# A change to a kernel

A Trainium2 kernel in raw Bass. Each change is traced through the code before it is run; then its result is given, and at the end why.

## The inputs

From the reference program:

~~~python
D_MODEL = 1024
BATCH = 1
SEQ = 256
DEPTH = 2
GRID_W = 64
CTX_LEN = 256
D_FF = ((8 * D_MODEL // 3 + 255) // 256) * 256
HALF_STEP = 0.5
N_MOD = 9
RMS_EPS = 1e-6
NEG_INF = -1e30
CONV_CH = D_MODEL // 4
CONV_K = 3
POOL_CH = D_MODEL // 4
POOL_WINDOWS = (2, 4, 8, 16)
POOL_GROUP = POOL_CH // 4
NA_HEAD_DIM = 64
NA_CH = D_MODEL // 2
NA_HEADS = NA_CH // NA_HEAD_DIM
NA_KH_MAX = 8
NA_KW = 16
NA_QC = 16
NA_KB = NA_QC + NA_KW - 1
D_MIX = CONV_CH + POOL_CH + NA_CH
OFF_B = CONV_CH
OFF_C = 2 * CONV_CH
OFF_P = 3 * CONV_CH
OFF_Q = 3 * CONV_CH + POOL_CH
OFF_K = OFF_Q + NA_CH
OFF_V = OFF_K + NA_CH
D_IN = OFF_V + NA_CH
HEAD_DIM = 64
SWA_Q_HEADS = 8
SWA_KV_HEADS = 2
SWA_WINDOW = 128
SB_HEADS = 8
SB_Q_BLOCK = 128
MOBA_HEADS = 8
MOBA_BLOCK = 256
MOBA_TOPK = 3
MOBA_Q_CHUNK = 16
BRANCH_WIDTH = 512
N_BRANCHES = 3
D_FF_2 = 2816
CONV_WIDTH = 3
ROPE_THETA = 10000.0
D_IN_2 = sum(IN_SIZES)
_drawn_inputs = setup_inputs
def setup_inputs(seed=0):
    out = dict(first_inputs(seed))
    for name, value in second_inputs(seed + 1).items():
        if name != "x":
            out[name + "_2"] = value
    return out
def setup_inputs(seed=0):
    import zlib
    import numpy as np
    out = dict(_drawn_inputs(seed))
    spreads = {}
    factors = {'b_mod': 2.696,
     'norm_g': 3.592,
     'rpb': 8.0,
     'norm_mix_2': 3.762,
     'sinks_2': 7.261,
     'norm_ffn_2': 2.798,
     'conv_b_2': 5.707,
     'norm_final_2': 2.822}
    for name, (base, spread) in spreads.items():
        noise = np.random.default_rng([zlib.crc32(name.encode()), seed]).standard_normal(out[name].shape)
        drawn = base * np.exp(spread * noise) if base else spread * noise
        out[name] = __import__('jax').numpy.asarray(drawn.astype(out[name].dtype))
    for name, factor in factors.items():
        out[name] = (out[name] * factor).astype(out[name].dtype)
    return out
~~~

## The kernel

This version passes the check below. Parts that the changes do not touch are left out, as marked.

~~~python
import concourse.bass as bass
from concourse import mybir
from contextlib import ExitStack
import numpy as np
F32 = mybir.dt.float32
F32R = mybir.dt.float32r
ALU = mybir.AluOpType
ACT = mybir.ActivationFunctionType
AX = mybir.AxisListType
P = 128
D = 1024
KD = D // P
S = 256
DEPTH = 2
# ... lines 15 to 28 left out
Y_ORDER = (4, 5, 6, 0, 1, 2, 3, 7)
Y_JOINT = 3
SLOTS = 4
AHEAD = 3
ROLL = 15 * 31
QUAD = 512
START_QUADS = 4
FINAL_TURNS = {4: (0,), 5: (1,), 6: (2, 3), 7: (4,)}
FINAL_LATE = (5, 6)
LAYER_QUADS = 9 * D // QUAD
# ... lines 39 to 78 left out
        self.kind, self.n, self.k, self.width, self.source, self.start = kind, n, k, width, source, start
# ... lines 80 to 83 left out
def build_program(nc, x, c, ctx, c_ctx, w_mod, b_mod, norm_g, ffn_w_in, ffn_w_out, w_in, conv_w, pool_w,
                  pool_scale, rpb, w_out, final_g, norm_mix_2, w_in_2, b_gate_2, sinks_2, w_branch_2,
                  w_out_2, norm_ffn_2, w_up_2, conv_w_2, conv_b_2, w_down_2, norm_final_2, consts, out):
    K = 1024
# ... lines 88 to 101 left out
    X = fixed("X", [P, KD, 512], F32, region["x"])
    H_both = fixed("H_both", [P, 2, KD, 512], F32R, region["h"])
    H_hi, H_lo = H_both[:, 0, :, :], H_both[:, 1, :, :]
    G_both = fixed("G_both", [P, 2, 8, 512], F32R, region["g"])
    G_hi, G_lo = G_both[:, 0, :, :], G_both[:, 1, :, :]
    U = fixed("U", [P, N_IN, 512], F32, region["g"])
# ... lines 108 to 112 left out
    tokens_in = fixed("tokens_in", [P, 4, D], F32, region["g"])
# ... lines 114 to 116 left out
    mod_rows = fixed("mod_rows", [P, QUAD], F32, region["mod"] + 4 * K)
# ... lines 118 to 138 left out
    w_hi = fixed("w_hi", [P, SLOTS, 1024], F32R, region["hi"])
    w_lo = fixed("w_lo", [P, SLOTS, 1024], F32R, region["lo"])
# ... lines 141 to 154 left out
    ones = small("ones", [P, P])
# ... lines 156 to 208 left out
    ident, rot, tri = table("ident"), table("rot"), table("tri")
    psum = nc.alloc_psum_tensor("psum", [P, 8, 512], F32)
    bank = [psum[:, b, :] for b in range(8)]
# ... lines 212 to 227 left out
    hi_done = sem("hi_done")
    lo_done = sem("lo_done")
    acc_done = sem("acc_done")
    acc_free = sem("acc_free")
    quad_in = [sem("quad_in0"), sem("quad_in1")]
    piece_in = [sem(f"piece_in{p}") for p in range(2 * START_QUADS)]
# ... lines 234 to 239 left out
    quad_rows = sem("quad_rows")
# ... lines 241 to 243 left out
    quad_summed = sem("quad_summed")
# ... lines 245 to 260 left out
    rstd_spread = sem("rstd_spread")
# ... lines 262 to 270 left out
    h_hi_done = sem("h_hi_done")
    h_lo_done = sem("h_lo_done")
# ... lines 273 to 302 left out
    c_ready = sem("c_ready")
# ... lines 304 to 334 left out
        if kind in ("glu", "conv_glu"):
# ... lines 336 to 342 left out
        before = [p for what, p in plan if what == "gemm"][-1:]
# ... lines 344 to 374 left out
        nm = dict(kind=kind, r=n_norm[0], h0=splits[0], a0=affines[0], x0=raws[0], rs0=rs_count[0],
                  sq0=sets["sq"], add0=sets["add"], set0=sets["set"], root0=sets["root"], half0=sets["half"], **more)
# ... lines 377 to 432 left out
    for layer in range(DEPTH):
        last = layer == DEPTH - 1
# ... lines 435 to 530 left out
        for pair in range(4):
# ... lines 532 to 568 left out
        for pair in range(4):
# ... lines 570 to 585 left out
    for kind, ph in plan:
# ... lines 587 to 638 left out
    for kind, ph in plan:
# ... lines 640 to 673 left out
    def quad_weights(q0, i, half):
        if isinstance(i, int):
            layer, col = (q0 + i) // LAYER_QUADS, (q0 + i) % LAYER_QUADS * QUAD
        else:
            layer = (q0 + 1) // LAYER_QUADS
            col = (q0 - layer * LAYER_QUADS) * QUAD + i * QUAD
# ... lines 680 to 710 left out
    def at_least(eng, semaphore, value):
        if isinstance(value, int) and value <= 0:
            return
        eng.wait_ge(semaphore, value)
# ... lines 715 to 718 left out
        if ph.kind in ("glu",) or (m == "h" and ph.more.get("dst") == "U"):
# ... lines 720 to 730 left out
    def _(sp):
# ... lines 732 to 735 left out
        def sp_tokens():
            for tb in range(4):
                src = (x if tb < 2 else ctx).rearrange("b (t p) d -> p (b t) d", p=P)
                sp.dma_start(tokens_in[:, tb:tb + 1, :], src[:, tb % 2:tb % 2 + 1, :]).then_inc(s_tok[tb], 16)
            w1 = ffn_w_in[0, 0].rearrange("(k p) (h c) -> p k h c", p=P, h=2)
            for j in range(START_QUADS):
                for p in (2 * j, 2 * j + 1):
                    at_least(sp, quad_pe, p - 5)
                    col = (D if p % 2 == 0 else 0) + 2 * P * j
                    sp.dma_start(piece_buf[p % 6][:, :, :], kpc(w_mod[0])[:, :, col:col + 2 * P]).then_inc(piece_in[p], 16)
# ... lines 746 to 755 left out
        def load_quad(q0, i):
            for half in range(2):
                if isinstance(i, int) and q0 + i == START_QUADS:
                    sp.wait_ge(quad_pe, 2 * START_QUADS - 1 + half)
                else:
                    sp.wait_ge(quad_step, 16 * (q0 - START_QUADS) - 8 + 8 * half + 16 * i)
                sp.dma_start(quad_ring[half][:, :, :], quad_weights(q0, i, half)).then_inc(quad_in[half], 16)
        for kind, ph in plan:
# ... lines 764 to 791 left out
    def _(act):
        def split_ahead(ph, u, i):
# ... lines 794 to 799 left out
            act.activation(w_hi[:, slot, :], raw[:, slot, :], ACT.Copy).then_inc(hi_done, 1)
# ... lines 801 to 806 left out
        ins.then_inc(c_ready, 1)
# ... lines 808 to 814 left out
        def first_split(t):
            if t < SLOTS:
                act.wait_ge(first_in[t], 16)
            act.wait_ge(raw_in[t % SLOTS], 16 * (t // SLOTS + 1))
            at_least(act, slot_free, t - 3)
            act.activation(w_hi[:, t % SLOTS, :], raw[:, t % SLOTS, :], ACT.Copy).then_inc(hi_done, 1)
        def square(r, k, src, gain=None):
# ... lines 822 to 831 left out
        def square_half(nm, s, k):
# ... lines 833 to 838 left out
            act.activation(sq[:, k % 2, s * S:s * S + S], X[:, k, s * S:s * S + S], ACT.Square).then_inc(sq_done, 1)
# ... lines 840 to 843 left out
        def high_half(nm, s, k):
            seg = nm["seg"]
            act.wait_ge(n_mul, nm["a0"] + KD * s + k + 1)
            act.activation(H_hi[:, k, s * S:s * S + S], nm["tile"][:, k, :], ACT.Identity,
                           bias=modv[:, seg, 0, k, s:s + 1]).then_inc(h_hi_done, 1)
# ... lines 849 to 872 left out
        def act_gemm(ph):
            k = ph.kind
            squares = k == "residual" and ph.more["stats"]
            def square_after(f):
                act.wait_ge(acc_free, ph.start + f + 1)
                src = X[:, f, 0:ph.width] if ph.more["seg"] is not None else X2[:, f, :]
                nm = ph.more.get("raw_split")
                if "ends" in ph.more:
                    square(ph.more["norm_next"], f, src)
                    act.activation(T2[:, f, :], src, ACT.Copy, scale=vec("norm_final", f)).then_inc(final_gain, 1)
                    return
                square(ph.more["norm_next"], f, src, vec("final_g", f) if nm and nm["kind"] == "double" else None)
                if nm:
                    if nm["kind"] == "double":
                        act.wait_ge(gain_done, 1)
                    act.activation(XG_hi[:, f, :], src, ACT.Copy, scale=gain_of(nm, f)).then_inc(xg_hi, 1)
# ... lines 889 to 891 left out
            def step(i, first, last, n_units=ph.stride):
                for u in range(n_units):
# ... lines 894 to 903 left out
                    if k == "glu" and ph.two:
# ... lines 905 to 909 left out
                        act.wait_ge(acc_done, t + 1)
# ... lines 911 to 918 left out
                    elif k == "glu":
                        step_end = ph.start + ph.stride * (i + 1)
                        if v < 2:
                            act.wait_ge(acc_done, t + 1)
# ... lines 923 to 928 left out
                    elif k == "conv_glu":
# ... lines 930 to 940 left out
                        else:
                            act.wait_ge(acc_done, t + 1)
# ... lines 943 to 953 left out
            def merged_hi(u):
# ... lines 955 to 957 left out
                ins.then_inc(h_hi_done, 2)
# ... lines 959 to 1000 left out
        def act_norm(nm):
# ... lines 1002 to 1015 left out
            if nm["kind"] == "first":
                for k in range(KD):
# ... lines 1018 to 1020 left out
                    act.activation(H_hi[:, k, :], T1[:, k, :], ACT.Copy).then_inc(h_hi_done, 1)
# ... lines 1022 to 1024 left out
            elif nm["kind"] == "mod":
                seg = nm["seg"]
                for k in range(KD):
                    act.wait_ge(n_mul, nm["a0"] + k + 1)
                    act.activation(H_hi[:, k, 0:S], T1[:, k, 0:S], ACT.Identity, bias=modv[:, seg, 0, k, 0:1]) \
                       .then_inc(h_hi_done, 1)
            elif nm["kind"] in ("plain", "double"):
                for k in range(KD):
                    act.wait_ge(n_mul, nm["a0"] + k + 1)
                    act.activation(H2_hi[:, k, :], T2[:, k, :], ACT.Copy).then_inc(h_hi_done, 1)
# ... lines 1035 to 1049 left out
        def act_unit(at_, q, part, parts, split=True):
# ... lines 1051 to 1053 left out
            if part == parts - 1:
                f = ph.more["tiles"][q]
                width = ph.more["widths"][q]
                src = bank[q % 2][:, 0:width]
                act.wait_ge(acc_done, ph.start + q + 1)
                if at_["block"] == 1:
                    act.activation(U[:, f, 0:width], src, ACT.Copy).then_inc(acc_free, 1)
                elif f < N_QKV:
                    act.activation(U2[:, f, :], src, ACT.Copy).then_inc(acc_free, 1)
# ... lines 1063 to 1065 left out
        def act_scores(j):
            n, c0, what = j["n"], j["c0"], j["what"]
            act.wait_ge(max_done, n + 1)
            at_least(act, pt_done, n - 1)
# ... lines 1070 to 1086 left out
        def act_turn(j):
# ... lines 1088 to 1090 left out
            at_least(act, pv_done, j["free_t"])
# ... lines 1092 to 1098 left out
        def act_sb_log(z):
            j = z["pair"]
            act.wait_ge(sb_log, z["log0"] + 8 + j)
            act.activation(sb_e[j][:, :, :], sb_e[j][:, :, :], ACT.Ln, bias=ones[:, 0:1]).then_inc(sb_log, 1)
# ... lines 1103 to 1110 left out
        def act_attend(at_):
            split, turned = set(), set()
            for what, arg in at_["items"]:
                if what == "unit":
                    act_unit(at_, *arg, split=arg[0] not in split)
                elif what == "scores":
# ... lines 1117 to 1120 left out
                    if arg["what"] == "swa" and arg["pair"] > 0:
                        last = at_["jobs"][arg["pair"] - 1]
                        act_turn(last)
                        turned.add(last["n"])
# ... lines 1125 to 1140 left out
        for kind, ph in plan:
# ... lines 1142 to 1152 left out
    def _(dve):
        def split_ahead(ph, u, i):
# ... lines 1155 to 1158 left out
            dve.wait_ge(hi_done, t + 1)
            dve.tensor_tensor(w_lo[:, slot, :], raw[:, slot, :], w_hi[:, slot, :].bitcast(F32),
                              ALU.subtract).then_inc(lo_done, 1)
# ... lines 1162 to 1165 left out
        def dve_tokens():
            for q in range(8):
                tb, h = q // 2, q % 2
                dve.wait_ge(init_t, q + 2)
                dve.tensor_copy(X[:, 4 * h:4 * h + 4, tb * P:tb * P + P], bank[q % 4].rearrange("p (f t) -> p f t", t=P)) \
# ... lines 1171 to 1174 left out
            dve.wait_ge(init_t, 11)
            dve.tensor_copy(vecs[:, 2 * P:n_rows], bank[7][:, 0:n_rows - 2 * P]).then_inc(init_copy, 1)
        def dve_gains():
            dve.wait_ge(init_copy, 10)
            dve.tensor_tensor(gain2[:, :], vec("final_g", 0, KD), vec("norm_mix", 0, KD), ALU.mult).then_inc(gain_done, 1)
        def piece_rows(p):
            a = p % 2
            dve.wait_ge(quad_pe, p + 1)
            at_least(dve, quad_turned, p - 1)
# ... lines 1184 to 1190 stand in the diff
            n = 16 * (q - START_QUADS)
            for k in (2 * u, 2 * u + 1):
                if k % 4 == 0:
                    dve.wait_ge(quad_in[k // 4], 16 * (q - START_QUADS + 1))
                if k == 0:
                    at_least(dve, quad_folded, 3 * (q - START_QUADS) - 2)
                w = quad_ring[k // 4][:, k % 4, :]
                for s in range(2):
                    if k == 0:
# ... lines 1200 to 1205 left out
        def quad_reduce(q):
            n = q - START_QUADS
            dve.wait_ge(quad_step, 16 * n + 16)
            dve.tensor_reduce(quad_cols[:, 0, :], quad_acc[:, :, :].rearrange("p s (b c) -> p (s b) c", c=32), AX.X, ALU.add,
                              apply_transpose=True).then_inc(quad_folded, 1)
        def quad_fold(q):
            n = 3 * (q - START_QUADS)
            dve.wait_ge(quad_folded, n + 1)
            dve.wait_ge(quad_summed, q + START_QUADS)
# ... lines 1215 to 1219 left out
            dve.wait_ge(quad_moved, q - START_QUADS + 1)
# ... lines 1221 to 1225 left out
            ins.then_inc(quad_summed, 1)
        def first_split(t):
            dve.wait_ge(hi_done, t + 1)
            dve.tensor_tensor(w_lo[:, t % SLOTS, :], raw[:, t % SLOTS, :], w_hi[:, t % SLOTS, :].bitcast(F32),
                              ALU.subtract).then_inc(lo_done, 1)
# ... lines 1231 to 1237 left out
        def pair_scale(j):
            dst = modv[:, 0, 1, 2 * j:2 * j + 2, :]
            dve.wait_ge(quad_summed, 2 * j + 1)
            mod_stepped(dve.tensor_tensor(dst, dst, spread_vec("b_mod", KD + 2 * j), ALU.add))
            mod_stepped(dve.scalar_tensor_tensor(dst, dst, 1.0, spread_vec("norm_g", 2 * j), ALU.add, ALU.mult))
        def pair_shift(j):
            dst = modv[:, 0, 0, 2 * j:2 * j + 2, :]
            ready = mod_ready if j == START_QUADS - 1 else pair_ready
            dve.wait_ge(quad_summed, 2 * j + 2)
# ... lines 1247 to 1261 stand in the diff
                    dve.wait_ge(n_mul, nm["a0"] + k + 1)
                    for s in range(2):
                        cols = slice(s * S, s * S + S)
                        ins = dve.tensor_scalar(T1[:, k, cols], T1[:, k, cols], modv[:, 0, 1, k, s:s + 1],
                                                modv[:, 0, 0, k, s:s + 1], ALU.mult, ALU.add)
                    ins.then_inc(first_t, 1)
                first_split(j)
# ... lines 1269 to 1278 stand in the diff
            n = (a1 - a0) * KD
            dst = modv[:, seg, a0:a1, :, :].rearrange("p a k s -> p (a k) s")
            dve.wait_ge(quad_summed, 6 * seg + 2 * a1 + START_QUADS)
            for s in range(2):
                ins = dve.tensor_tensor(dst[:, :, s], dst[:, :, s], vec("b_mod", layer * 72 + i * 24 + a0 * KD, n), ALU.add)
            if part == "scale" or i != 1:
                mod_steps[0] += 1
                ins.then_inc(mod_step, 1)
                dve.wait_ge(mod_step, mod_steps[0])
# ... lines 1288 to 1296 left out
        def spread_raw(ph, u):
            nm = ph.more["raw_first"]
            o = bank[(ph.start + u) % 4][:, 0:S]
            dve.wait_ge(acc_done, ph.start + u + 1)
            dve.tensor_tensor(o, o, spread_copy[:, :], ALU.mult).then_inc(rs_done, 1)
        def raw_low(ph, f):
            nm = ph.more["raw_split"]
            src = X[:, f, 0:S] if nm["kind"] == "double" else X2[:, f, :]
# ... lines 1305 to 1307 left out
            dve.scalar_tensor_tensor(XG_lo[:, f, :], src, gain_of(nm, f), XG_hi[:, f, :].bitcast(F32), ALU.mult, ALU.subtract) \
               .then_inc(xg_lo, 1)
        def evict_half(ph, nm, s, u):
# ... lines 1311 to 1314 left out
            else:
                dve.wait_ge(acc_done, ph.start + f + 1)
            dve.scalar_tensor_tensor(X[:, f, cols], o[:, cols], modv[:, ph.more["seg"], 2, f, s:s + 1], X[:, f, cols],
                                     ALU.mult, ALU.add).then_inc(half_free if s == 0 else acc_free, 1)
        def diag_half(nm, s):
# ... lines 1320 to 1323 left out
            for tb in (2 * s, 2 * s + 1):
                ins = dve.tensor_scalar(rstd_diag[:, tb, :], ident, rstd_tok[:, tb:tb + 1], None, ALU.mult)
            ins.then_inc(diag_done, 1)
        def scale_half(nm, s, k):
            seg = nm["seg"]
            if k == 0:
                dve.wait_ge(rstd_spread, nm["set0"] + s + 1)
                dve.wait_ge(mod_ready, 2 * seg + 1)
            if s == 1:
                dve.wait_ge(h_lo_done, nm["h0"] + k + 1)
            dve.scalar_tensor_tensor(nm["tile"][:, k, :], X[:, k, s * S:s * S + S], modv[:, seg, 1, k, s:s + 1], STATS[s][:, 0:S],
                                     ALU.mult, ALU.mult).then_inc(n_mul, 1)
        def low_half(nm, s, k):
            cols = slice(s * S, s * S + S)
            dve.wait_ge(h_hi_done, nm["h0"] + KD * s + k + 1)
            dve.scalar_tensor_tensor(H_lo[:, k, cols], nm["tile"][:, k, :], modv[:, nm["seg"], 0, k, s:s + 1],
                                     H_hi[:, k, cols].bitcast(F32), ALU.add, ALU.subtract).then_inc(h_lo_done, 1)
# ... lines 1341 to 1365 left out
        def scaled_store(ph, u):
            t = ph.start + u
            dve.wait_ge(acc_done, t + 1)
            dve.tensor_scalar(U[:, ph.more["f0"] + u, 0:ph.width], bank[t % 4][:, 0:ph.width], SCALE, None, ALU.mult) \
               .then_inc(acc_free, 1)
        def scaled_raw(ph, u):
            t = ph.start + u
            dve.wait_ge(acc_done, t + 1)
            dve.tensor_tensor(U2[:, ph.more["f0"] + u, :], bank[t % 4][:, 0:S], spread_copy[:, :], ALU.mult).then_inc(acc_free, 1)
        def dve_gemm(ph):
# ... lines 1376 to 1385 left out
            def step(i, first, last, n_units=ph.stride):
# ... lines 1387 to 1389 left out
                for u in range(n_units):
# ... lines 1391 to 1410 left out
                    elif k == "glu":
                        if v >= 2:
                            g = ph.g0 + 2 * i + v - 2
                            dve.wait_ge(acc_done, t + 1)
# ... lines 1415 to 1438 left out
                    elif k == "residual":
                        f = 4 * i + u
                        dve.wait_ge(acc_done, t + 1)
# ... lines 1442 to 1444 left out
                        elif ph.two:
                            dve.scalar_tensor_tensor(X[:, f, 0:S], bank[b][:, S:2 * S], modv[:, ph.more["seg"], 2, f, 0:1],
                                                     X[:, f, 0:S], ALU.mult, ALU.add).then_inc(parts_added, 1)
# ... lines 1448 to 1462 left out
                    elif k == "store":
                        f = ph.more["f0"] + 4 * i + u
                        dst = U if ph.more["dst"] == "U" else U2
                        dve.wait_ge(acc_done, t + 1)
# ... lines 1467 to 1472 left out
                    elif k == "branch":
# ... lines 1474 to 1477 left out
                        dve.wait_ge(acc_done, t + 1)
# ... lines 1479 to 1521 left out
        def dve_norm(nm):
# ... lines 1523 to 1544 left out
            dve.wait_ge(rstd_spread, nm["set0"] + 1)
            if kind == "mod":
                dve.wait_ge(mod_ready, 2 * nm["seg"] + 1)
                seg = nm["seg"]
                for k in range(KD + 2):
# ... lines 1550 to 1552 left out
                    if k >= 2:
                        dve.wait_ge(h_hi_done, nm["h0"] + k - 1)
                        dve.scalar_tensor_tensor(H_lo[:, k - 2, 0:S], T1[:, k - 2, 0:S], modv[:, seg, 0, k - 2, 0:1],
                                                 H_hi[:, k - 2, 0:S].bitcast(F32), ALU.add, ALU.subtract).then_inc(h_lo_done, 1)
            else:
                dve.tensor_copy(spread_copy[:, :], spread_of(nm)).then_inc(rs_copied, 1)
                for k in range(KD):
# ... lines 1560 to 1567 left out
                    src = X[:, k, 0:S] if kind == "double" else X2[:, k, :]
                    dve.scalar_tensor_tensor(T2[:, k, :], src, gain_of(nm, k), spread_of(nm), ALU.mult, ALU.mult).then_inc(n_mul, 1)
# ... lines 1570 to 1597 left out
        def dve_pooled(mx):
            w = mx["streams"] * S
            dve.wait_ge(mix_act, mx["act0"] + 2 + 2 * mx["streams"])
            src = U[:, 6:8, 0:w]
            dve.tensor_copy(U_r[:, 16:18, 0:w], src).then_inc(mix_split, 1)
            dve.wait_ge(mix_split, 2 * mx["layer"] + 1)
            dve.tensor_tensor(U_r[:, 18:20, 0:w], src, U_r[:, 16:18, 0:w].bitcast(F32), ALU.subtract).then_inc(mix_split, 1)
# ... lines 1605 to 1637 left out
        def dve_scores(at_, j):
            n, c0, what, pair = j["n"], j["c0"], j["what"], j["pair"]
            dve.wait_ge(sc_done, n + 1)
            if what == "near":
# ... lines 1642 to 1649 left out
                dve.tensor_reduce(neg_max[:, c0:c0 + 2], score2, AX.X, ALU.max, negate=True).then_inc(max_done, 1)
# ... lines 1651 to 1693 left out
        def dve_split_out(j, hi, lo):
            src = out_cols(j)
            dve.wait_ge(pv_done, j["pv"])
            dve.tensor_copy(hi, src).then_inc(o_step, 1)
            dve.wait_ge(o_step, j["out"])
            dve.tensor_tensor(lo, src, hi.bitcast(F32), ALU.subtract).then_inc(o_done, 1)
# ... lines 1700 to 1709 left out
            dve.scalar_tensor_tensor(sb_z[:, z["pair"], :, :], score2[:, :, 0:384], SCALE, mask, ALU.mult, ALU.add) \
# ... lines 1711 to 1761 left out
        for kind, ph in plan:
# ... lines 1763 to 1777 left out
    def _(pool):
# ... lines 1779 to 1791 left out
        def bias_load(layer):
            for b in range(2):
                for h in range(8):
                    src = bass.AP(tensor=rpb.tensor, offset=rpb[layer, h].offset + (5 - b) * 31 - 48,
                                  ap=[[1, 64], [31, 6], [1, 64]])
                    pool.dma_start(bias_t[64 * b:64 * b + 64, h, :, :], src).then_inc(s_bias, 16)
# ... lines 1798 to 1821 left out
        def pool_gemm(ph):
            k, width = ph.kind, ph.width
            if k in ("glu", "conv_glu"):
                hi, lo = (G_hi, G_lo) if k == "glu" else (G2_hi, G2_lo)
                def step(i, first, last):
# ... lines 1827 to 1838 left out
            elif k == "branch":
                for u in range(4):
                    for e in range(2):
                        f = 2 * u + e
                        pool.wait_ge(h_hi_done, ph.h0 + 2 * u + 2)
                        pool.tensor_tensor(H2_lo[:, f, :], merged[:, f, :], H2_hi[:, f, :].bitcast(F32),
                                           ALU.subtract).then_inc(h_lo_done, 1)
        def pool_mixers(mx):
# ... lines 1847 to 1854 left out
            for s in range(streams):
# ... lines 1856 to 1860 left out
                src, dst = pool_a, pool_b
                for g, (left, right, lo_, hi_) in enumerate(((1, 0, 1, 280), (1, 1, 2, 279), (2, 2, 4, 277), (4, 4, 8, 272))):
                    step(pool.tensor_tensor(dst[:, :, lo_:hi_], src[:, :, lo_ - left:hi_ - left],
                                           src[:, :, lo_ + right:hi_ + right], ALU.add))
# ... lines 1865 to 1867 left out
                    src, dst = dst, src
# ... lines 1869 to 1875 left out
        def pool_norm(nm):
# ... lines 1877 to 1881 left out
            elif kind in ("plain", "double"):
                for k in range(KD):
                    pool.wait_ge(h_hi_done, nm["h0"] + k + 1)
                    pool.tensor_tensor(H2_lo[:, k, :], T2[:, k, :], H2_hi[:, k, :].bitcast(F32), ALU.subtract).then_inc(h_lo_done, 1)
        for kind, ph in plan:
# ... lines 1887 to 1904 left out
    def _(pe):
        def pe_vectors(tile):
            pe.transpose(bank[6 + tile][:, 0:P], rows_in[:, tile, :], ident).then_inc(init_t, 1)
        def pe_late_vectors():
            pe.wait_ge(s_rows_late, 16 * (len(late_pieces) - ACT_PIECES))
            pe.wait_ge(quad_summed, 2 * START_QUADS)
            for tile in range(2, n_row_tiles):
                used, col = min(P, n_rows - tile * P), (tile - 2) * P
                ins = pe.transpose(bank[7][:, col:col + used], rows_in[0:used, tile, :], ident[0:used, 0:used])
            ins.then_inc(init_t, 1)
        def pe_tokens():
            for q in range(8):
# ... lines 1917 to 1919 left out
                    pe.wait_ge(init_copy, q - 2)
                for f in range(4):
                    ins = pe.transpose(bank[q % 4][:, f * P:f * P + P], tokens_in[:, tb, (4 * h + f) * P:(4 * h + f) * P + P], ident)
                ins.then_inc(init_t, 1)
            pe.wait_ge(s_rows, 16 * ACT_PIECES)
            pe_vectors(1)
        pe.wait_ge(s_ident, 16)
        pe.wait_ge(memset_done, 3)
        pe.wait_ge(s_rows_first, 16 * first_pieces)
# ... lines 1929 to 1935 stand in the diff
                    k = 4 * half + j
                    ins = pe.matmul(bank[5 + a][32 * j:32 * j + 32, 0:2 * P], c_pad[:, k, :], piece_buf[p % 6][:, k, :],
# ... lines 1938 to 1987 stand in the diff
            return product(o[:, 0:ph.width], slot, k, xh, xl, start, stop)
        def two_part(ph, b, k):
            both = H_both if ph.kind == "glu" else G_both if ph.more["seg"] is not None else G2_both
            wh, wl = (w[:, b, k * P:k * P + P] for w in (w_hi, w_lo))
            if k == 0:
                pe.matmul(bank[b][:, :], wh, both[:, :, k, 0:S], start=True, stop=False)
                return pe.matmul(bank[b][:, 0:S], wl, both[:, 0, k, 0:S], start=False, stop=False)
            pe.matmul(bank[b][:, 0:S], wl, both[:, 0, k, 0:S], start=False, stop=False)
            return pe.matmul(bank[b][:, :], wh, both[:, :, k, 0:S], start=False, stop=k == ph.k - 1)
        def product(o, slot, k, xh, xl, start, stop):
            wh, wl = (w[:, slot, k * P:k * P + P] for w in (w_hi, w_lo))
            pe.matmul(o, wh, xh, start=start, stop=False)
            pe.matmul(o, wl, xh, start=False, stop=False)
            return pe.matmul(o, wh, xl, start=False, stop=stop)
        def residual_halves(ph):
            nm, kk = ph.more["halves"], ph.k
            for s in range(2):
                cols = slice(s * S, s * S + S)
                for u in range(4):
                    t, b = ph.start + 4 + u, (ph.start + u) % 4
                    if s == 0:
                        pe.wait_ge(lo_done, t + 1)
# ... lines 2010 to 2022 left out
                    ins.then_inc(half_done if s == 0 else acc_done, 1)
        def step_halved(ph):
            nm = ph.more["halved"]
            streams = ph.width // S
            def half_unit(s, u, k):
                cols = slice(s * S, s * S + S)
                b = (ph.start + u) % 4
                return product(bank[b][:, cols], b, k, H_hi[:, k, cols], H_lo[:, k, cols], k == 0, k == KD - 1)
            def weights_of(u):
                pe.wait_ge(lo_done, ph.start + u + 1)
                pe.wait_ge(acc_free, ph.start + u - 3)
            for s in range(streams):
                final = s == streams - 1
                first = nm["h0"] + KD * s + 1
                if s == 0:
                    weights_of(0)
                    weights_of(1)
                    for k in range(4):
                        pe.wait_ge(h_lo_done, first + k)
# ... lines 2042 to 2047 left out
                    for k in range(4, KD):
                        pe.wait_ge(h_lo_done, first + k)
                        for u in range(3):
                            ins = half_unit(0, u, k)
                            if final and k == KD - 1:
                                ins.then_inc(acc_done, 1)
# ... lines 2054 to 2058 left out
                    if final:
                        ins.then_inc(acc_done, 1)
                else:
                    for k in range(KD):
                        pe.wait_ge(h_lo_done, first + k)
                        for u in range(2):
                            ins = half_unit(s, u, k)
                            if k == KD - 1:
                                ins.then_inc(acc_done, 1)
                    for u in range(2, 4):
                        for k in range(KD):
                            ins = half_unit(s, u, k)
                        ins.then_inc(acc_done, 1)
        def stats_half(nm, s):
            pe.wait_ge(sq_added, nm["add0"] + 6 + 3 * s)
            for tb in range(2):
                pe.matmul(STATS[s][:, tb:tb + 1], sq_sum[:, s * S + tb * P:s * S + tb * P + P], ones[:, 0:1], start=tb == 0, stop=False)
            pe.wait_ge(sq_done, nm["sq0"] + 8 + 4 * s)
            for tb in range(2):
                ins = pe.matmul(STATS[s][:, tb:tb + 1], sq[:, 1, s * S + tb * P:s * S + tb * P + P], ones[:, 0:1],
                                start=False, stop=tb == 1)
            ins.then_inc(stat_done, 1)
        def spread_half(nm, s):
            pe.wait_ge(diag_done, nm["set0"] + s + 1)
            pe.matmul(STATS[s][:, 0:S], ones[:, :], rstd_diag[:, 2 * s:2 * s + 2, :], start=True, stop=True) \
              .then_inc(rstd_spread, 1)
            if s == 1:
                spread_read.append((n_mul, nm["a0"] + 2 * KD))
        def raw_units(ph, n, nm):
# ... lines 2088 to 2091 left out
            for v in range(n):
                pe.wait_ge(lo_done, ph.start + v + 1)
# ... lines 2094 to 2101 left out
            for k in range(kk - 2, kk):
                pe.wait_ge(xg_lo, nm["x0"] + k + 1)
                for v in range(n):
                    ins = raw_product(v, k)
                    if k == kk - 1:
                        ins.then_inc(acc_done, 1)
        def pe_gemm(ph):
# ... lines 2109 to 2112 left out
            def step(i, first, last, n_units=ph.stride):
# ... lines 2114 to 2120 left out
                for u in range(n_units):
# ... lines 2122 to 2132 left out
                    if joint and u == 0:
# ... lines 2134 to 2142 left out
                        for v, k in order:
                            if k == 0:
                                pe.wait_ge(lo_done, t + v + 1)
# ... lines 2146 to 2149 left out
                            wh, wl = (w[:, (b + v) % 4, k * P:k * P + P] for w in (w_hi, w_lo))
# ... lines 2151 to 2153 left out
                            else:
                                pe.matmul(o, wh, xh[:, k, 0:width], start=k == 0, stop=False)
                                pe.matmul(o, wl, xh[:, k, 0:width], start=False, stop=False)
                                ins = pe.matmul(o, wh, xl[:, k, 0:width], start=False, stop=k == kk - 1)
                            if k == kk - 1:
                                ins.then_inc(acc_done, 1)
# ... lines 2160 to 2164 left out
                    pe.wait_ge(lo_done, t + 1)
# ... lines 2166 to 2173 left out
                    at_least(pe, acc_free, value)
                    if ph.kind == "branch":
                        for half in range(2):
                            for k in range(kk):
                                wh = w_hi[:, b, k * 256 + half * P:k * 256 + half * P + P]
                                wl = w_lo[:, b, k * 256 + half * P:k * 256 + half * P + P]
                                o = bank[b][:, half * S:half * S + S]
                                pe.matmul(o, wh, xh[:, 4 * i + k, :], start=k == 0, stop=False)
                                pe.matmul(o, wl, xh[:, 4 * i + k, :], start=False, stop=False)
                                ins = pe.matmul(o, wh, xl[:, 4 * i + k, :], start=False, stop=k == kk - 1)
# ... lines 2184 to 2186 left out
                    else:
                        for k in range(kk):
                            if v == 0 and (first and moving_wait(ph, k) or after_raw(ph, i)):
                                pe.wait_ge(*moving_wait(ph, k))
                            wh, wl = w_hi[:, b_w, k * P:k * P + P], w_lo[:, b_w, k * P:k * P + P]
# ... lines 2192 to 2195 left out
                            pe.matmul(o, wh, xh[:, k, 0:width], start=k == 0, stop=False)
                            pe.matmul(o, wl, xh[:, k, 0:width], start=False, stop=False)
                            ins = pe.matmul(o, wh, xl[:, k, 0:width], start=False, stop=k == kk - 1)
                    ins.then_inc(acc_done, 1)
# ... lines 2200 to 2231 left out
        def pe_stats(nm):
# ... lines 2233 to 2239 left out
            for tb in range(width // P):
                pe.matmul(stat[:, tb:tb + 1], sq_sum[:, tb * P:tb * P + P], ones[:, 0:1], start=tb == 0, stop=False)
            pe.wait_ge(sq_done, nm["sq0"] + KD)
            for tb in range(width // P):
                ins = pe.matmul(stat[:, tb:tb + 1], sq[:, 1, tb * P:tb * P + P], ones[:, 0:1], start=False,
                                stop=tb == width // P - 1)
            ins.then_inc(stat_done, 1)
        def final_turn(f):
# ... lines 2248 to 2250 left out
            for tb in range(2):
                ins = pe.transpose(bank[4 + 2 * tb + f // 4][:, f % 4 * P:f % 4 * P + P], T2[:, f, tb * P:tb * P + P], ident)
            if f >= KD - 2:
                ins.then_inc(final_t, 1)
        def pe_spread(nm):
            width = stat_width(nm)
            pe.wait_ge(diag_done, nm["set0"] + 1)
            pe.matmul(STAT[:, 0:width], ones[:, :], rstd_diag[:, 0:width // P, :], start=True, stop=True) \
              .then_inc(rstd_spread, 1)
            if nm["kind"] in ("mod", "first"):
                spread_read.append((n_mul, nm["a0"] + KD))
            elif nm["kind"] != "final":
                spread_read.append((acc_free, nm["next"].start + 4))
        def pe_norm_stats(nm):
            if "next" not in nm:
                if nm["kind"] == "final":
                    for f in FINAL_LATE:
                        final_turn(f)
# ... lines 2269 to 2275 stand in the diff
            mx = at_["mixed"]
            pe.wait_ge(s_small, 16 + 64 * (mx["layer"] + 1))
            pe.wait_ge(exp_done, at_["jobs"][-1]["n"] + 1)
            for s in range(mx["streams"]):
                pe.wait_ge(mix_pool, mx["q_pool"][s])
                for j in range(2):
                    pe.matmul(bank[4 + s][:, j * S:j * S + S], pool_bd[:, j, :], pool_c[:, s, j, :], start=True, stop=True) \
                      .then_inc(mix_pe, 1)
        def pe_mix_step(at_, k):
# ... lines 2285 to 2291 left out
            first, last = k == Y_ORDER[0], k == Y_ORDER[-1]
            if first:
                pe.wait_ge(acc_free, ph.start)
            for v in range(Y_JOINT):
                b = (ph.start + v) % 4
                if first:
                    pe.wait_ge(lo_done, ph.start + v + 1)
                ins = y_product(ph, bank[b], b, k, first, last)
                if last:
                    ins.then_inc(acc_done, 1)
        def pe_unit(at_, q, part, parts):
# ... lines 2303 to 2305 left out
            xh, xl = (H_hi, H_lo) if at_["block"] == 1 else (H2_hi, H2_lo)
            if part == 0:
                pe.wait_ge(lo_done, t + 1)
                pe.wait_ge(acc_free, ph.start + max(q - 1, 0))
            for k in range(KD // parts * part, KD // parts * (part + 1)):
                if at_["block"] == 2 and q == 0:
                    pe.wait_ge(h_lo_done, at_["h0"] + k + 1)
                wh, wl = (w[:, t % SLOTS, k * P:k * P + P] for w in (w_hi, w_lo))
                o = bank[q % 2][:, 0:width]
                pe.matmul(o, wh, xh[:, k, 0:width], start=k == 0, stop=False)
                pe.matmul(o, wl, xh[:, k, 0:width], start=False, stop=False)
                ins = pe.matmul(o, wh, xl[:, k, 0:width], start=False, stop=k == KD - 1)
            if part == parts - 1:
                ins.then_inc(acc_done, 1)
        def pe_turn_v(at_, j):
            src = U if at_["block"] == 1 else U2
            tiles = vt_tiles(at_, j)
            pe.wait_ge(acc_free, stored(at_, tiles[-1]))
            at_least(pe, misc_read, at_["misc_at"]["v", j])
            col = 0
            for tile in tiles:
                for tb in range(4 if at_["block"] == 1 else 2):
                    ins = pe.transpose(MISC[:, col:col + P], src[:, tile, tb * P:tb * P + P], ident)
                    col += P
            ins.then_inc(vt_t, 1)
        def pe_rope(at_, r):
            w, t0 = len(r["tiles"]), r["tiles"][0]
            pe.wait_ge(acc_free, stored(at_, r["tiles"][-1]))
            at_least(pe, misc_read, at_["misc_at"]["r", r["r"]])
            pe.matmul(MISC[:, 0:w * S], rot, U2[:, t0:t0 + w, :], start=True, stop=True).then_inc(rope_pe, 1)
        def pe_scores(at_, j):
            n, pair, what = j["n"], j["pair"], j["what"]
            at_least(pe, exp_done, n)
# ... lines 2339 to 2363 left out
        def pe_turn(at_, j):
            n, what = j["n"], j["what"]
            pe.wait_ge(p_ready, n + 1)
            at_least(pe, pt_copy, n)
# ... lines 2368 to 2373 left out
            for e in range(2):
                for i, c in enumerate(cols):
                    ins = pe.transpose(turn2[:, e, i * P:i * P + P], probs[:, n % 2, e, c:c + P], ident)
            ins.then_inc(pt_done, 1)
        def pe_values(at_, j):
            n, pair, what = j["n"], j["pair"], j["what"]
            pe.wait_ge(pt_copy, n + 1)
            at_least(pe, o_done, j["out_free"])
# ... lines 2382 to 2463 left out
        for kind, ph in plan:
# ... lines 2465 to 2494 left out
~~~

## The check

Each version is built for the chip and then run in the instruction-level simulator with its race detector on. The run must end, and the outputs must be finite and agree with the reference within bounds. A version can fail by a data race, a semaphore race, a deadlock, NaN or inf, wrong values, a read of memory that it has not written, or a refusal by the build. The simulator fills memory that was never written with NaN and refuses most reads of bytes that still belong to an earlier tile.

## Change 1, to the kernel above

~~~diff
--- before.py
+++ after.py
@@ -1184,7 +1184,7 @@
             dve.tensor_copy(mod_rows[:, 2 * P * a:2 * P * a + 2 * P], bank[5 + a][:, 0:2 * P]).then_inc(quad_rows, 1)
         def piece_sums(p):
             a, j = p % 2, p // 2
-            src = bank[7][:, 2 * P * a:2 * P * a + 2 * P].rearrange("p (u j r) -> p u r j", j=4, r=32)[:, :, 0:2, :]
+            src = bank[5 + a][:, 0:2 * P].rearrange("p (u j r) -> p u r j", j=4, r=32)[:, :, 0:2, :]
             dve.wait_ge(quad_turned, p + 1)
             dve.tensor_reduce(modv[:, 0, 1 - a, 2 * j:2 * j + 2, :], src, AX.X, ALU.add).then_inc(quad_summed, 1)
         def quad_products(q, u):
@@ -1247,15 +1247,20 @@
             dve.tensor_tensor(dst, dst, spread_vec("b_mod", 2 * j), ALU.add).then_inc(ready, 1)
             dve.wait_ge(ready, 1 if j == START_QUADS - 1 else j + 1)
         def first_norm(nm):
-            for j in range(START_QUADS):
-                piece_rows(2 * j)
-                if j == 0:
-                    dve.wait_ge(rstd_spread, 1)
+            def spread_pair(j):
                 for k in (2 * j, 2 * j + 1):
                     dve.tensor_tensor(T1[:, k, :], X[:, k, :], STAT[:, :], ALU.mult).then_inc(n_mul, 1)
-                piece_rows(2 * j + 1)
+            piece_rows(0)
+            piece_rows(1)
+            dve.wait_ge(rstd_spread, 1)
+            spread_pair(0)
+            for j in range(START_QUADS):
+                if j:
+                    piece_rows(2 * j)
                 piece_sums(2 * j)
                 pair_scale(j)
+                if j:
+                    piece_rows(2 * j + 1)
                 piece_sums(2 * j + 1)
                 pair_shift(j)
                 for k in (2 * j, 2 * j + 1):
@@ -1269,10 +1274,13 @@
                 for k in (2 * j, 2 * j + 1):
                     dve.wait_ge(h_hi_done, k + 1)
                     dve.tensor_tensor(H_lo[:, k, :], T1[:, k, :], H_hi[:, k, :].bitcast(F32), ALU.subtract).then_inc(h_lo_done, 1)
+                if j + 1 < START_QUADS:
+                    spread_pair(j + 1)
+            first_split(4)
+            first_split(5)
             dve_late_vectors()
             dve_gains()
-            for t in range(4, 7):
-                first_split(t)
+            first_split(6)
         def dve_mod(seg, part):
             layer, i = seg // 3, seg % 3
             a0, a1 = (0, 2) if part == "scale" else (2, 3)
@@ -1929,7 +1937,7 @@
         pe_vectors(0)
         def piece_products(p):
             a = p % 2
-            at_least(pe, quad_rows, p - 1)
+            at_least(pe, quad_summed, p - 1)
             pe.wait_ge(piece_in[p], 16)
             for half in range(2):
                 for j in range(4):
@@ -1938,50 +1946,55 @@
                                     start=half == 0, stop=half == 1)
             ins.then_inc(quad_pe, 1)
         def piece_turn(p):
-            col = 2 * P * (p % 2)
+            a = p % 2
             pe.wait_ge(quad_rows, p + 1)
-            at_least(pe, quad_summed, p)
-            for u in range(2):
-                ins = pe.transpose(bank[7][:, col + u * P:col + u * P + P], mod_rows[:, col + u * P:col + u * P + P], ident)
+            for u in (2 * a, 2 * a + 1):
+                ins = pe.transpose(bank[5 + a][:, u % 2 * P:u % 2 * P + P], mod_rows[:, u * P:u * P + P], ident)
             ins.then_inc(quad_turned, 1)
+        def pe_spare():
+            pe.matmul(bank[0][:, :], ones[:, :], X[:, 0, :], start=True, stop=True)
         def pe_quads():
-            pe.wait_ge(c_ready, 1)
             pe.wait_ge(init_copy, 10)
-            for p in range(2):
-                piece_products(p)
-                piece_turn(p)
+            piece_turn(0)
+            piece_turn(1)
+            pe_spare()
             piece_products(2)
         def first_units(ph):
-            def unit(k, v):
+            def factors(k, v):
                 col = v // 2 * 4 * P + k % 2 * 2 * P + v % 2 * P
-                wh, wl = (w[:, k // 2, col:col + P] for w in (w_hi, w_lo))
-                o = bank[v][:, :]
-                pe.matmul(o, wh, H_hi[:, k, :], start=k == 0, stop=False)
-                pe.matmul(o, wl, H_hi[:, k, :], start=False, stop=False)
-                return pe.matmul(o, wh, H_lo[:, k, :], start=False, stop=k == KD - 1)
-            for k in range(KD - 2):
-                j = k // 2
-                if k % 2 == 0:
-                    pe.wait_ge(lo_done, j + 1)
-                pe.wait_ge(h_lo_done, k + 1)
+                return (w[:, k // 2, col:col + P] for w in (w_hi, w_lo))
+            for j in range(START_QUADS):
+                pair, last = (2 * j, 2 * j + 1), j == START_QUADS - 1
+                if last:
+                    pe_late_vectors()
+                pe.wait_ge(hi_done, j + 1)
+                for k in pair:
+                    pe.wait_ge(h_hi_done, k + 1)
+                    for v in range(4):
+                        wh, wl = factors(k, v)
+                        pe.matmul(bank[v][:, :], wh, H_hi[:, k, :], start=k == 0, stop=False)
+                    if k == 2 * j and not last:
+                        piece_turn(2 * j + 2)
+                if not last:
+                    piece_products(2 * j + 3)
+                pe.wait_ge(lo_done, j + 1)
+                for k in pair:
+                    for v in range(4):
+                        wh, wl = factors(k, v)
+                        pe.matmul(bank[v][:, :], wl, H_hi[:, k, :], start=False, stop=False)
+                    if k == 2 * j and not last:
+                        piece_turn(2 * j + 3)
+                pe.wait_ge(h_lo_done, 2 * j + 2)
                 for v in range(4):
-                    ins = unit(k, v)
-                    if k % 2 == 0 and v == 1:
-                        piece_products(2 * j + 3)
-                        piece_turn(2 * j + 2)
-                if k % 2 == 0:
-                    piece_turn(2 * j + 3)
-                else:
+                    for k in pair:
+                        wh, wl = factors(k, v)
+                        ins = pe.matmul(bank[v][:, :], wh, H_lo[:, k, :], start=False, stop=k == KD - 1)
+                    if last:
+                        ins.then_inc(acc_done, 1)
+                if not last:
                     ins.then_inc(slot_free, 1)
                     if j < 2:
                         piece_products(2 * j + 4)
-            pe_late_vectors()
-            pe.wait_ge(lo_done, 4)
-            pe.wait_ge(h_lo_done, KD)
-            for v in range(4):
-                for k in (KD - 2, KD - 1):
-                    ins = unit(k, v)
-                ins.then_inc(acc_done, 1)
         spread_read = []
         def y_product(ph, o, slot, k, start, stop):
             xh, xl = U_r[:, Y_HI[k], 0:ph.width], U_r[:, Y_LO[k], 0:ph.width]
@@ -2269,7 +2282,11 @@
                     pe_stats(nm)
                     final_turn(KD - 1)
                     return
-                if nm["kind"] != "first":
+                if nm["kind"] == "first":
+                    pe.wait_ge(c_ready, 1)
+                    piece_products(0)
+                    piece_products(1)
+                else:
                     pe_stats(nm)
                 pe_spread(nm)
         def pe_pooled(at_):
~~~

### Trace

1. The hunks in order.
   - `piece_sums`: the source moves from bank 7 to bank 5+a, columns 0:256.
   - `first_norm` (DVE): `spread_pair` is hoisted, so rows 0 and 1 come first, and each pair's T1 multiply runs at the end of the previous trip. Touches T1, STAT, `n_mul`, `quad_rows`.
   - Tail of `first_norm`: splits 4 and 5 go before `dve_late_vectors`, split 6 after `dve_gains`.
   - `piece_products`: the wait changes from `quad_rows` to `quad_summed`, p-1.
   - `piece_turn`: writes bank 5+a and drops its `quad_summed` wait. `pe_spare` is new and writes bank 0.
   - `pe_quads`: turns 0 and 1, the spare, products 2; the `c_ready` wait leaves.
   - `first_units`: per pair, all hi products, then the lo-weight products, then the H_lo products, with turns and products between them.
   - `pe_norm_stats`: for "first", `c_ready` and products 0 and 1 come before `pe_spread`.

2. Indices of the turn. For a=0, u=0,1 reads `mod_rows` columns 0 and 128 into bank 5 columns 0 and 128. For a=1, u=2,3 reads columns 256 and 384 into bank 6 columns 0 and 128. `piece_rows` fills `mod_rows[:, 2*P*a:...]`, and `piece_sums` reads `bank[5 + a][:, 0:2 * P]`. The three agree, and the reduced view keeps its shape.

3. Can the turn overwrite the product before DVE has copied it? `piece_turn(p)` keeps `pe.wait_ge(quad_rows, p + 1)`, which the copy of piece p from that bank increments. Closed. Can products p+2 overwrite the turned data? Products p waits for `quad_summed` >= p-1, which is p-2's reduce: products 2 needs 1, products 7 needs 6. Closed. `mod_rows` half a is rewritten only after `quad_turned` >= p-1, which is turn p-2. Closed.
   DVE reads the pieces in banks 5 and 6 only between these semaphores, so no bank conflict appears between the pieces. In the Trainium skill's PSUM page the bits are cleared per bank and quadrant. Products clear with `start=half == 0` in each quadrant, and no accumulation is open in that bank when the transposes come.

4. Products 1 now writes bank 6 before the `init_copy` 10 wait. Is `pe_vectors(0)`, written to `bank[6 + tile]` with tile 0, already copied out? The copying line is left out. `pe_tokens` waits for `init_copy, q - 2` before reusing bank q%4. For q=7, token q-4=3 is the fourth token copy, yet the value is 5, so one copy precedes the tokens. The ten copies waited for match 8 tokens and 2 vector tiles. The copy before the tokens is thus tile 0's, and PE has seen count 5 before the norm. Bank 7, tile 1's bank, is not written by the pieces any more. No printed line before this uses bank 5. The printed counts support safety.

5. Is `c_ready` before `pe_spread` a cycle? `ins.then_inc(c_ready, 1)` stands at the top level of the ACT block, ahead of its plan loop, so it cannot follow ACT work that needs the spread. Products 0 and 1 need only `piece_in`, whose loads wait for `quad_pe` p-5, nothing for p up to 5. DVE's rows 0 and 1 need `quad_pe` 1 and 2, both issued before the spread; PE then spreads once `diag_done` arrives. Rows 0 before `rstd_spread` also stood in the old order. No cycle in printed lines.

6. `pe_spare`: output [128,512] fp32 is one bank; operands are `ones` and X[:,0,:], both F32. X's copies are covered by `pe.wait_ge(init_copy, 10)`, `ones` was available to the statistics, and `memset_done` 3 has been waited for. Bank 0's token reads are in the same ten copies. The first unit later starts bank 0 with `start=True` on PE. The Trainium skill's TensorE page says matmuls complete in program order, so the stale product is replaced.

7. Trip j=0. PE: turns 0 and 1 (`quad_turned` 2), products 2 after `quad_summed` 1 (`quad_pe` 3). DVE: T1[0,1], sums 0, scale, sums 1, shift, affine, split 0, H_lo 0 and 1, T1[2,3], then rows 2 (`quad_pe` 3, `quad_turned` 1). PE: hi k=0 after `h_hi_done` 1, turn 2 on `quad_rows` 3, hi k=1, products 3 on `quad_summed` 2. DVE j=1: sums 2, then rows 3 on `quad_pe` 4. PE: lo k=0, turn 3 on `quad_rows` 4, lo k=1, the H_lo products on `h_lo_done` 2, then products 4 on `quad_summed` 3. DVE never waits for a PE item that stands behind PE's own wait.

8. Middle and last. j=1: turn 4 (rows 4 on `quad_pe` 5), products 5 on `quad_summed` 4, turn 5, products 6 on `quad_summed` 5. j=2: turn 6, products 7 on `quad_summed` 6, turn 7. j=3: `pe_late_vectors` needs `quad_summed` 8; DVE sums 7 needs `quad_turned` 8, already issued. The eight pieces each run once and in order, so `quad_pe` 7 and 8 for SP's quad loads keep their meaning.

9. Tail: DVE's splits 4 and 5 wait for `hi_done` 5 and 6; ACT needs `slot_free` 1 and 2, given at the ends of j=0 and j=1. `slot_free` comes from the last H_lo matmul, after every read of that slot, hi and lo. The late transposes (`init_t` 11) are issued before the last hi products and do not depend on split 4. Split 6 needs `slot_free` 3, from the end of j=2. Does an unseen SP wait hold the second raw load behind the late vectors? The lines are left out; nothing printed suggests it.

10. Arithmetic: each bank v gets hi·Hhi, lo·Hhi and hi·Hlo for k=0..7. Only k=0's hi product has `start`, and only k=7's H_lo product has `stop`. `acc_done` rises once per v. Between them PE writes only banks 5, 6 and 7. `factors` returns a generator of two, unpacked correctly. Hi products wait for `hi_done` and `h_hi_done`, the lo product for `lo_done`, the last for `h_lo_done` 2j+2.

11. T1 and STAT: T1 pair j+1 is written earlier, and the affine still waits for `n_mul` a0+k+1. STAT was read between pieces in the old order while banks 0-3 and 5-7 were all in use, so it lies in none of these; new writes avoid it. Whether T1's unseen address overlaps another buffer cannot be settled from printed lines, but the shift in time is under one trip.

12. No printed fault survives. The riskiest new access is products 1 into bank 6 ahead of `init_copy` 10, closed by the `init_copy, q - 2` waits in `pe_tokens`. The forecast is a pass, with the remaining doubt in lines left out.

Verdict before the run: it passes the check (chance of passing: 88 in 100).

### Result

The version passed the check. It also gave the right result on a Trainium2 chip.

## Why change 1 passed

A near version read memory that it had not written, or went out of bounds:

~~~text
RuntimeError: Attempt to read data for sbuf tensor tokens_in_58 (id: 15) accessed memory that's potentially conflicting with
  - T1_54 (line 97, 
~~~

From that version to this one:

~~~diff
--- before.py
+++ after.py
@@ -1185,5 +1185,5 @@
         def piece_sums(p):
             a, j = p % 2, p // 2
-            src = bank[7][:, 2 * P * a:2 * P * a + 2 * P].rearrange("p (u j r) -> p u r j", j=4, r=32)[:, :, 0:2, :]
+            src = bank[5 + a][:, 0:2 * P].rearrange("p (u j r) -> p u r j", j=4, r=32)[:, :, 0:2, :]
             dve.wait_ge(quad_turned, p + 1)
             dve.tensor_reduce(modv[:, 0, 1 - a, 2 * j:2 * j + 2, :], src, AX.X, ALU.add).then_inc(quad_summed, 1)
@@ -1938,5 +1938,5 @@
         def piece_products(p):
             a = p % 2
-            at_least(pe, quad_rows, p - 1)
+            at_least(pe, quad_summed, p - 1)
             pe.wait_ge(piece_in[p], 16)
             for half in range(2):
@@ -1947,12 +1947,11 @@
             ins.then_inc(quad_pe, 1)
         def piece_turn(p):
-            col = 2 * P * (p % 2)
+            a = p % 2
             pe.wait_ge(quad_rows, p + 1)
-            at_least(pe, quad_summed, p - 1)
-            for u in range(2):
-                ins = pe.transpose(bank[7][:, col + u * P:col + u * P + P], mod_rows[:, col + u * P:col + u * P + P], ident)
+            for u in (2 * a, 2 * a + 1):
+                ins = pe.transpose(bank[5 + a][:, u % 2 * P:u % 2 * P + P], mod_rows[:, u * P:u * P + P], ident)
             ins.then_inc(quad_turned, 1)
         def pe_spare():
-            pe.matmul(bank[0][:, :], ones[:, :], tokens_in[:, 0, 0:512], start=True, stop=True)
+            pe.matmul(bank[0][:, :], ones[:, :], X[:, 0, :], start=True, stop=True)
         def pe_quads():
             pe.wait_ge(init_copy, 10)
~~~

The most exposed new access is the operand of the added `pe_spare`. This version has `pe.matmul(bank[0][:, :], ones[:, :], X[:, 0, :], start=True, stop=True)`, issued after `pe.wait_ge(init_copy, 10)`. That wait covers the eight token copies into X, and X is placed in `region["x"]`, so its bytes are written and still its own. The product left in bank 0 is never read: the first unit's `start=k == 0` matmul on the same in-order engine replaces it.

The near version read `tokens_in[:, 0, 0:512]` there. The message says that this read touches memory potentially conflicting with T1. `tokens_in` is only staging in `region["g"]`; once X holds the tokens, its bytes are reused. T1's address is left out, so the overlap rests on the message, and the conflicting write is likely the first `spread_pair`. The rule comes from the message and the check's statement: most reads of bytes that still belong to another tile are refused, and this matmul's read was refused even though its result is discarded.

The other differing lines move the turn from bank 7 to bank 5+a. They are kept right by `pe.wait_ge(quad_rows, p + 1)` before the turn and `at_least(pe, quad_summed, p - 1)` before the next product in that bank.

The trace in hindsight. The forecast was right. Step 6 decided the near version's point: it tied the X read to `init_copy` 10 and bank 0 to the later `start`. It did not ask which staging buffers were already dead.

Step 7 is false in "DVE never waits for a PE item that stands behind PE's own wait". Rows 3 wait for `quad_pe` 4, given by products 3, which stand behind PE's waits for `quad_rows` 3 and `quad_summed` 2. There is no cycle because rows 2 and sums 1 precede rows 3 on DVE.

Step 4 inferred tile 0's copy from counts, step 9 left SP's order open, and step 11 rested on T1's and STAT's unseen places. The pass settles these for this version in the checker; the chip run gave the right result. Step 12 ranked bank 6 above the spare's operand.

To carry over. When a change adds a matmul whose result is discarded, check its operands like any others: each must be written and still own its bytes at that point, above all where a staging buffer shares a region with a tile written later.
